# A change to a kernel

A Trainium2 kernel in Tile. Each change is traced through the code before it is run; then its result is given, and at the end why.

## The inputs

From the reference program:

~~~python
D_MODEL = 1024
BATCH = 1
SEQ = 1024
DEPTH = 1
N_META = 16
EPS = 1e-6
N_BRANCH = 4
POOL_WINDOWS = (2, 4, 8, 16)
POOL_GROUP = 64
POOL_W = POOL_GROUP * 4
MLA_HEADS = 8
QK_NOPE = 64
QK_ROPE = 32
V_DIM = 64
Q_RANK = 256
KV_RANK = 128
ROPE_THETA = 10000.0
MLA_W = MLA_HEADS * V_DIM
Q_BLOCK = 128
CONF_W = 256
CONF_K = 31
SC_W = 256
SC_K = 3
IN_SPLITS = (POOL_W, POOL_W,
             Q_RANK, KV_RANK, QK_ROPE, MLA_W,
             2 * CONF_W, CONF_W,
             3 * SC_W, SC_W,
             N_BRANCH * D_MODEL)
IN_W = sum(IN_SPLITS)
N_MEM = 256
D_MIX = D_MODEL
ML_HEADS = 4
ML_DH = D_MIX // 2 // ML_HEADS
ML_W = ML_HEADS * ML_DH
ML_CHUNK = 64
CONV_W = 4
FX_HEADS = 8
FX_DH = (D_MIX - ML_W) // FX_HEADS
FX_W = FX_HEADS * FX_DH
X_HEADS = 4
X_DH = D_MODEL // X_HEADS
D_FF = 4 * D_MODEL
IN_SIZES = (2 * ML_W, ML_W, ML_W, ML_HEADS, ML_HEADS, FX_W, FX_W, FX_W, FX_HEADS)
IN_COLS = 4 * ML_W + 2 * ML_HEADS + 3 * FX_W + FX_HEADS
def setup_inputs(seed=0):
    out = dict(first_inputs(seed))
    for name, value in second_inputs(seed + 1).items():
        if name != "x":
            out[name + "_2"] = value
    return out
def setup_inputs(seed=0):
    import zlib
    import numpy as np
    out = dict(_drawn_inputs(seed))
    spreads = {}
    factors = {'gate_bias': 8.0,
     'q_norm_g': 8.0,
     'kv_norm_g': 8.0,
     'conf_dw_b': 4.3,
     'conf_ln_g': 2.965,
     'conf_ln_b': 7.571,
     'ml_conv_b_2': 8.0,
     'ml_b_i_2': 64.0,
     'ml_b_f_2': 42.072,
     'fx_b_f_2': 34.928,
     'ln_x_2': 6.886,
     'ln_mem_2': 4.911}
    for name, (base, spread) in spreads.items():
        noise = np.random.default_rng([zlib.crc32(name.encode()), seed]).standard_normal(out[name].shape)
        drawn = base * np.exp(spread * noise) if base else spread * noise
        out[name] = __import__('jax').numpy.asarray(drawn.astype(out[name].dtype))
    for name, factor in factors.items():
        out[name] = (out[name] * factor).astype(out[name].dtype)
    return out
~~~

## The kernel

This version passes the check below. Parts that the changes do not touch are left out, as marked.

~~~python
import math
from contextlib import ExitStack
import numpy as np
import concourse.bass as bass
import concourse.tile as tile
from concourse import mybir
from concourse.masks import make_identity
F32 = mybir.dt.float32
F32R = mybir.dt.float32r
BF16 = mybir.dt.bfloat16
AF = mybir.ActivationFunctionType
ALU = mybir.AluOpType
AX = mybir.AxisListType
PSUM = bass.MemoryType.PSUM
DRAM = bass.MemoryType.DRAM
D = 1024
S = 1024
META = 16
L = S + META
EPS = 1e-6
NEG = -1.0e30
SLOTS = {"B": (1056, 38), "S2": (512, 14), "S1": (256, 10), "st": (16, 24), "P": (512, 8)}
PV, PG, CQ, CKV, KR, MG, CA, CGATE, CG, SB, SC, SX, SG, GL = (
    0, 256, 512, 768, 896, 928, 1440, 1696, 1952, 2208, 2464, 2720, 2976, 3232)
MQ, MK, MV, MO, MI, MF, FQ, FK, FV, FF = 0, 512, 1024, 1536, 2048, 2052, 2056, 2568, 3080, 3592
def pieces(n):
    k = -(-n // 512)
    base = (n // k) // 2 * 2
    out, o = [], 0
    for i in range(k):
        w = base if i < k - 1 else n - o
        out.append((o, w))
        o += w
    assert max(w for _, w in out) <= 512
    return out
def weave(main, fill):
    n = 0
    for i, m in enumerate(main):
        m()
        while n * len(main) < (i + 1) * len(fill):
            fill[n]()
            n += 1
    for f in fill[n:]:
        f()
def interleave(a, b):
    s = [((i + 0.5) / len(x), x[i]) for x in (a, b) for i in range(len(x))]
    return [f for _, f in sorted(s, key=lambda t: t[0])]
# ... lines 48 to 50 left out
    def __init__(self, eng, mem):
        self.eng, self.mem = eng, mem
    def __getattr__(self, f):
        fn = getattr(self.eng, f)
        def call(*args, **kw):
            ins = fn(*args, **kw)
            self.mem.touched(ins, args, kw)
            return ins
        return call
class Mem:
    def __init__(self, tc, sb, pp, last):
        self.tc, self.sb, self.pp = tc, sb, pp
        self.last = last
        self.now = 0
        self.owner = {}
        self.use = []
        self.slot_of = []
        self.log = []
        self.free = {c: list(range(n)) for c, (_, n) in SLOTS.items()}
        self.dies = {}
        self.first = {}
        self.pending = {}
        self.ring = 0
        if last is not None:
            for b, t in enumerate(last):
                self.dies.setdefault(t, []).append(b)
    def new(self, cls, dt, nm):
# ... lines 78 to 96 left out
        t = pool.tile([128, w], dt, tag=f"{cls}{s}", bufs=1, name=f"{nm}_{b}")
        self.owner[t.tensor.name] = b
        return t
    def touched(self, ins, args, kw):
# ... lines 101 to 107 left out
        for b in bufs:
# ... lines 109 to 112 left out
            if b in self.pending:
                self.tc.add_manual_dep(i, self.pending.pop(b), mybir.DependencyInfo(
# ... lines 115 to 122 left out
class X:
    def __init__(self, ker, nk, meta=False):
        self.ker, self.nk, self.t = ker, nk, {}
        self.n = (512 + (META if meta else 0), 512)
        self.off = (META if meta else 0, 0)
    def bufs(self, c, b):
        if (c, b) not in self.t:
            self.t[c, b] = tuple(self.ker.R(2 * self.n[c], nm) for nm in ("xh", "xl"))
        return self.t[c, b]
    def get(self, c, k):
        n = self.n[c]
        return tuple(t[:, (k % 2) * n:(k % 2) * n + n] for t in self.bufs(c, k // 2))
    def main(self, c, k):
        return tuple(t[:, self.off[c]:] for t in self.get(c, k))
    def tok(self, t, k):
        return tuple(v[:, 128 * (t % 4):128 * (t % 4) + 128] for v in self.main(t // 4, k))
class Panel:
    def __init__(self, ker, w, c0, x, evac, fin=None):
        self.ker, self.src, self.x, self.evac, self.fin = ker, (w, c0), x, evac, fin
        self.w, self.left = None, 2
    def step(self, c):
        k = self.ker
        if self.w is None:
            self.w = k.wT(*self.src)
        ps = k.ps()
        k.gemm_T(ps, self.w, self.x, c)
        self.evac(slice(512 * c, 512 * c + 512), ps)
        self.left -= 1
        if not self.left and self.fin is not None:
            self.fin()
    def steps(self):
        return [lambda: self.step(0), lambda: self.step(1)]
class Attend:
    def __init__(self, ker, c, scores, v, nm, bias, y, fin=None):
        self.ker, self.c, self.scores, self.v, self.nm, self.bias, self.y, self.fin = (
            ker, c, scores, v, nm, bias, y, fin)
        self.P = []
    def after(self, prev):
        s = [lambda: self.softmax(0), lambda: self.softmax(1)]
        if prev is not None:
            s += prev.rest()
        return s
    def rest(self):
        return [self.transposes, self.values]
    def softmax(self, j):
        k = self.ker
        act, dve, pool = k.act, k.dve, k.pool
        u = 2 * self.c + j
# ... lines 171 to 177 left out
        for i, (o, w) in enumerate(pc):
# ... lines 179 to 181 left out
            if self.bias is not None:
                m = p[:, o:o + w]
            elif i == len(pc) - 1:
                m = k.mask[:, 512 - w:]
            if m is not None:
# ... lines 187 to 190 left out
            pss.append(ps)
        dve.tensor_reduce(out=rs[:, 0:1], in_=mx[:, :len(pc)], axis=AX.X, op=ALU.max, negate=True)
        for i, (o, w) in enumerate(pc):
            act.activation(out=p[:, o:o + w], in_=pss[i], func=AF.Exp, bias=rs[:, 0:1], accum_out=sm[:, i:i + 1])
        if len(pc) > 1:
            dve.tensor_reduce(out=rs[:, 1:2], in_=sm[:, :len(pc)], axis=AX.X, op=ALU.add)
            dve.reciprocal(rs[:, 2:3], rs[:, 1:2])
        else:
# ... lines 199 to 201 left out
    def transposes(self):
        k, c, nm, P = self.ker, self.c, self.nm, self.P
        if nm:
            ps = k.ps()
# ... lines 206 to 210 left out
        for b in range(c + 1):
            th, tl = k.S2(dt=F32R), k.S2(dt=F32R)
            ps = k.ps()
            o = 0
            for kk in (2 * b, 2 * b + 1):
                for j in range(2):
                    if kk > 2 * c + j:
                        continue
                    k.tr(ps[:, o:o + 128], P[j][:, nm + kk * 128:nm + kk * 128 + 128])
                    o += 128
            k.split_ps(th[:, :o], tl[:, :o], ps[:, :o])
            self.PT.append((th[:, :256], tl[:, :256], 0))
            self.PT.append((th[:, 256:o], tl[:, 256:o], 512 - o))
        self.P = None
    def values(self):
        k, c, PT, V = self.ker, self.c, self.PT, self.v()
        ps = k.ps()
        h0, l0, _ = PT[0]
        k.mm(ps[:, :256], V[0], h0, True, False)
        if self.nm:
            k.mm(ps[:, :256], V[8], self.pm[0], False, False)
            k.mm(ps[:, :256], V[8], self.pm[1], False, False)
        for kk in range(1, 2 * c + 2):
            h, l, z = PT[kk]
            k.mm(ps[:, z:256], V[kk], h, False, False)
            k.mm(ps[:, z:256], V[kk], l, False, False)
        k.mm(ps[:, :256], V[0], l0, False, True)
        y = self.y()[:, 256 * c:256 * c + 256]
        t = k.S2()
        k.act.activation(out=t[:64, :256], in_=ps[64:128, :256], func=AF.Copy)
        k.act.activation(out=t[:64, 256:], in_=ps[:64, :256], func=AF.Copy)
        k.pool.tensor_tensor(out=y, in0=t[:64, :256], in1=t[:64, 256:], op=ALU.add)
        if self.fin is not None:
            self.fin()
class OutProj:
    def __init__(self, ker, x, w, resid, save, g, dst, post_g=None):
        self.ker, self.x, self.w, self.resid, self.save, self.g, self.dst = ker, x, w, resid, save, g, dst
        self.post_g, self.o, self.wt, self.done = post_g, {}, {}, set()
    def load(self, half):
        self.wt[half] = self.ker.tok_half(self.w, half)
    def tile(self, t, half):
        if (t, half) in self.done:
            return
        self.done.add((t, half))
        k = self.ker
        if half not in self.wt:
            self.load(half)
        ps = k.tok_tile(self.x, self.wt[half], t)
        if t not in self.o:
            self.o[t] = k.B(nm="o")
        k.act.activation(out=self.o[t][:, 512 * half:512 * half + 512], in_=ps, func=AF.Copy)
    def sums(self, c):
        k, o = self.ker, self.o
        for t in range(4 * c, 4 * c + 4):
            r = k.B(nm="res")
            k.sp.dma_start(r, self.resid[t])
            if self.post_g is not None:
                ss = k.st(1)
                k.sumsq(o[t], ss)
                rs = k.rstd(ss, D)
                k.dve.scalar_tensor_tensor(out=o[t], in0=o[t], scalar=rs, in1=self.gb, op0=ALU.mult, op1=ALU.mult)
            k.dve.tensor_tensor(out=o[t], in0=o[t], in1=r, op=ALU.add)
        return k.norm4([o[t] for t in range(4 * c, 4 * c + 4)], self.save, c)
    def run(self, fill):
        k = self.ker
        if self.post_g is not None:
            self.gb = k.B(nm="gb")
            k.sp.dma_start(self.gb, self.post_g.partition_broadcast(128))
        for t in range(8):
            self.tile(t, 0)
        for t in range(4):
            self.tile(t, 1)
        hn = self.sums(0)
        for t in range(4, 8):
            self.tile(t, 1)
        for f in k.to_T(hn, self.dst, 0, self.g):
            f()
        hn = self.sums(1)
        fill()
        for f in k.to_T(hn, self.dst, 1, self.g):
            f()
class Ker:
    def __init__(self, ctx, tc, a, out, last):
        self.tc, self.nc, self.a, self.out = tc, tc.nc, a, out
        nc = tc.nc
        self.sb = ctx.enter_context(tc.tile_pool(name="sb", bufs=1))
        pp = ctx.enter_context(tc.tile_pool(name="pp", bufs=1, space=PSUM))
        self.dr = ctx.enter_context(tc.tile_pool(name="dr", bufs=1, space=DRAM))
        self.mem = Mem(tc, self.sb, pp, last)
        self.pe, self.act, self.dve, self.pool, self.sp = (
            Eng(e, self.mem) for e in (nc.tensor, nc.scalar, nc.vector, nc.gpsimd, nc.sync))
        self.small = False
        self.lo = self.dve
        self.n = 0
    def name(self, s):
        self.n += 1
        return f"{s}_{self.n}"
    def B(self, dt=F32, w=1024, nm="b"):
        return self.mem.new("B", dt, nm)[:, :w]
    def R(self, w=1024, nm="r"):
        return self.mem.new("B", F32R, nm)[:, :w]
    def S2(self, w=512, dt=F32):
        return self.mem.new("S2", dt, "s2")[:, :w]
    def S1(self, w=256, dt=F32):
        return self.mem.new("S1", dt, "s1")[:, :w]
    def C(self, w, dt=F32, nm="c"):
        nm = self.name(nm)
        return self.sb.tile([128, w], dt, tag=nm, bufs=1, name=nm)
    def st(self, w=16):
        return self.mem.new("st", F32, "st")[:, :w]
    def ps(self):
        return self.mem.new("P", F32, "ps")
    def ws(self):
        return self.mem.new("B", F32, "ws")[:, :1024]
    def wr(self):
        return self.mem.new("B", F32R, "wr")[:, :1024]
    def split_sb(self, hi, lo, src):
        self.pool.tensor_scalar(out=hi, in0=src, scalar1=0.0, scalar2=1.0, op0=ALU.add, op1=ALU.mult)
        self.lo.tensor_tensor(out=lo, in0=src, in1=hi.bitcast(F32), op=ALU.subtract)
    def split_ps(self, hi, lo, src, scale=None):
        if scale is None:
            self.act.activation(out=hi, in_=src, func=AF.Copy)
            self.dve.tensor_tensor(out=lo, in0=src, in1=hi.bitcast(F32), op=ALU.subtract)
        else:
            self.act.activation(out=hi, in_=src, func=AF.Copy, scale=scale)
            self.dve.scalar_tensor_tensor(out=lo, in0=src, scalar=scale, in1=hi.bitcast(F32),
                                          op0=ALU.mult, op1=ALU.subtract)
    def mm(self, out, lhsT, rhs, start, stop):
        self.pe.matmul(out, lhsT, rhs, start=start, stop=stop)
    def mm3(self, out, ah, al, bh, bl, start, stop):
        self.mm(out, ah, bh, start, False)
        self.mm(out, ah, bl, False, False)
        self.mm(out, al, bh, False, stop)
    def tr(self, out, in_):
        p = in_.partition_size() if hasattr(in_, "partition_size") else in_.shape[0]
        self.pe.transpose(out, in_, self.ident[:p, :p])
    def wT(self, w, c0, nk=8, k0=0, n=128):
        m = 512 // n if self.small else 1024 // n
        out = []
        for a in range(0, nk, m):
            b = min(nk - a, m)
            s, h, l = (t[:, :b * n] for t in ((self.ws(), self.wr(), self.wr()) if b * n > 512 else
                                              (self.S2(), self.S2(dt=F32R), self.S2(dt=F32R))))
            self.sp.dma_start(s.rearrange("p (k c) -> p k c", k=b),
                              w[(k0 + a) * 128:(k0 + a + b) * 128, c0:c0 + n].rearrange("(k p) c -> p k c", p=128))
            self.split_sb(h, l, s)
            out += [(h[:, k * n:k * n + n], l[:, k * n:k * n + n]) for k in range(b)]
        return out
    def gemm_T(self, ps, w, x, c, o=0, n=512):
        for k, (wh, wl) in enumerate(w):
            xh, xl = x.get(c, k)
            self.mm3(ps[:, :n], wh, wl, xh[:, o:o + n], xl[:, o:o + n], k == 0, k == len(w) - 1)
    def rstd(self, ss, n, w=1):
        p = ss.shape[0]
        r = self.st(w)[:p]
        self.pool.tensor_scalar(out=r, in0=ss, scalar1=1.0 / n, scalar2=EPS, op0=ALU.mult, op1=ALU.add)
        r2 = self.st(w)[:p]
        self.pool.tensor_tensor(out=r2, in0=r, in1=self.mhalf[:p, :w], op=ALU.pow)
        return r2
    def sumsq(self, src, acc):
        j = self.junk[:src.shape[0], :src.shape[1]]
        self.act.activation(out=j, in_=src, func=AF.Square, accum_out=acc)
    def normalize(self, x):
        ss = self.st(1)
        self.sumsq(x, ss)
        r = self.rstd(ss, D)
        self.dve.tensor_scalar(out=x, in0=x, scalar1=r, scalar2=None, op0=ALU.mult)
    def to_T(self, hn, dst, c, g):
        def step(k):
            ps = self.ps()
            for j in range(4):
                self.tr(ps[:, j * 128:(j + 1) * 128], hn[j][:, k * 128:(k + 1) * 128])
            h, l = dst.main(c, k)
            self.split_ps(h, l, ps, g[:, k:k + 1])
        return [lambda k=k: step(k) for k in range(8)]
    def to_X(self, x):
        d = X(self, len(x))
        for c in range(2):
            for k, t in enumerate(x):
                h, l = d.get(c, k)
                self.split_sb(h, l, t[:, 512 * c:512 * c + 512])
        return d
# ... lines 393 to 418 left out
        for nm in names:
# ... lines 420 to 428 left out
        ps = self.ps()
# ... lines 430 to 432 left out
        for nm, o, r in where:
            self.col[nm] = t[:, o:o + r]
    def block1(self):
        a, act, dve, pool = self.a, self.act, self.dve, self.pool
        w_in = a["w_in"][0]
        hT = self.hT = X(self, 8, True)
        def load(c):
            hn = []
            for j in range(4):
                i = 4 * c + j
                x = self.B(nm="x")
                self.sp.dma_start(x, a["x"][0, i * 128:(i + 1) * 128])
                hn.append(x)
            return hn
# ... lines 447 to 489 left out
        def latent_T(c):
            for b in range(3):
                ps = self.ps()
                for j in range(4):
                    self.tr(ps[:, j * 128:(j + 1) * 128], ln[4 * c + j][:, b * 128:(b + 1) * 128])
                if b < 2:
                    self.split_ps(*cqT.get(c, b), ps, qg[:, b:b + 1])
                else:
                    o = META + 512 * c
                    self.split_ps(ckvT[0][:, o:o + 512], ckvT[1][:, o:o + 512], ps, kg[:, 0:1])
# ... lines 500 to 512 left out
        def meta_latent():
            ps = self.ps()[:META, :160]
            for k in range(8):
                h, l = hT.get(0, k)
                self.mm3(ps, h[:, :META], l[:, :META], wl[k][0][:, 256:], wl[k][1][:, 256:], k == 0, k == 7)
            ss = self.st(1)[:META]
            self.sumsq(ps[:, :128], ss)
# ... lines 520 to 527 left out
        def rope():
# ... lines 529 to 545 left out
                    for j in range(4):
                        o = 64 * (4 * c + j)
                        self.tr(ps[:, j * 128:(j + 1) * 128], kr[:, o:o + 128])
                    n, o = 512, META + 512 * c
                else:
                    self.tr(ps[:, :META], kr[:META, 512:640])
                    n, o = META, 0
                self.split_ps(h[64:, o:o + n], l[64:, o:o + n], ps[64:, :n])
            for e in range(1, 4):
                for d, s in zip(kT[e], kT[0]):
                    pool.tensor_scalar(out=d[64:], in0=s[64:].bitcast(F32), scalar1=0.0, scalar2=1.0, op0=ALU.add,
                                       op1=ALU.mult)
        mgd = self.dram_tiles(4, [128, 1024])
        def gate(f):
            self.sp.dma_start(mgd[f], self.silu_proj(MG + f * 128))
        weave([lambda i=i: latent(i) for i in range(4)], self.to_T(x1, hT, 1, g))
        meta()
        gate(0)
        latent_T(0)
        latent(4)
        latent(5)
        meta_latent()
        latent(6)
        latent(7)
        gate(1)
        latent_T(1)
        rope()
        gate(2)
        gate(3)
        keep = {}
        for key, t in hT.t.items():
            keep[key] = []
            for v in t:
                d = self.dr.tile(list(v.shape), F32, name=(nm := self.name("hs")), tag=nm)
                self.sp.dma_start(d, v.bitcast(F32))
                keep[key].append(d)
        hT = self.hT = X(self, 8, True)
        conf = self.conf_a()
        def reload(c):
            for b in range(4):
                for v, d in zip(hT.bufs(c, b), keep[c, b]):
                    self.pool.dma_start(v, d)
        tail = [lambda: reload(0), lambda: reload(1)] + conf[2]
        y = self.mla(cqT, ckvT, kT, mgd, tail)
        self.branches(y, conf)
    def mla(self, cqT, ckvT, kT, mgd, tail):
        a, act, dve, pool = self.a, self.act, self.dve, self.pool
        w_uq, w_ukv = a["w_uq"][0], a["w_ukv"][0]
        scale = 96.0 ** -0.5
        rq = self.B(nm="rq")
        self.sp.dma_start(rq[64:128], a["rope_q"])
        def pair(p):
            d = {"q": [None, None]}
            hs, vs = slice(0, 128), slice(128, 256)
            def weights():
                s = self.S1()
                for i in range(2):
                    self.sp.dma_start(s[:, 128 * i:128 * i + 128].rearrange("p (h c) -> p h c", h=2),
                                      w_ukv[:, 256 * p:256 * p + 256].rearrange("p (h i c) -> p i h c", h=2, i=2)[:, i])
                d["wkv"] = (self.S1(dt=F32R), self.S1(dt=F32R))
                self.split_sb(*d["wkv"], s)
                s = self.S2()
                s4 = s.rearrange("p (k h c) -> p k h c", k=2, h=2)
                for k in range(2):
                    self.sp.dma_start(s4[:, k, :, :96], w_uq[k * 128:(k + 1) * 128, 192 * p:192 * p + 192]
                                      .rearrange("p (h c) -> p h c", h=2))
                s3 = s.rearrange("p (a c) -> p a c", a=4)
                dve.tensor_copy(s3[:, :, 96:112], s3[:, :, 80:96])
                dve.tensor_copy(s3[:, :, 112:128], s3[:, :, 64:80])
                h, l = self.S2(dt=F32R), self.S2(dt=F32R)
                self.split_sb(h, l, s)
                d["wq"] = tuple(t.rearrange("p (k h c) -> p k h c", k=2, h=2) for t in (h, l))
            def keys(i, o, n):
                wkh, wkl = d["wkv"]
                d["k"] = kT[2 * (p % 2):2 * (p % 2) + 2]
                ps = self.ps()
                self.mm3(ps[:, :n], wkh[:, hs], wkl[:, hs], ckvT[0][:, o:o + n], ckvT[1][:, o:o + n],
                         True, True)
                for e in range(2):
                    self.split_ps(d["k"][e][0][:64, o:o + n], d["k"][e][1][:64, o:o + n], ps[64 * e:64 * e + 64, :n])
            def values(b):
# ... lines 627 to 630 left out
                if b < 2:
                    v = self.R(nm="v").rearrange("p (t c) -> p t c", t=8)
                    for j in range(4):
                        o = META + 128 * (4 * b + j)
                        self.mm3(ps[:, 128 * j:128 * j + 128], ckvT[0][:, o:o + 128], ckvT[1][:, o:o + 128],
                                 wkh[:, vs], wkl[:, vs], True, True)
                    self.split_ps(v[:, :, :64], v[:, :, 64:], ps.rearrange("p (t c) -> p t c", t=8))
                    for e in range(2):
                        d["v"][e] += [v[:, 2 * j + e] for j in range(4)]
                else:
                    v = self.S1(dt=F32R)[:META].rearrange("p (e c) -> p e c", e=2)
                    self.mm3(ps[:META, :128], ckvT[0][:, :META], ckvT[1][:, :META], wkh[:, vs], wkl[:, vs],
                             True, True)
                    self.split_ps(v[:, :, :64], v[:, :, 64:], ps[:META, :128].rearrange("p (e c) -> p e c", e=2))
                    for e in range(2):
                        d["v"][e].append(v[:, e])
            def queries(e, c):
# ... lines 648 to 653 left out
                for k in range(2):
                    self.mm3(ps, wq[0][:, k, e], wq[1][:, k, e], *cqT.get(c, k), k == 0, k == 1)
                act.activation(out=qf[:64, sl], in_=ps[:64], func=AF.Copy, scale=scale)
                dve.tensor_tensor(out=qf[64:, sl], in0=ps[64:], in1=rq[64:, sl], op=ALU.mult)
                if c == 1:
# ... lines 659 to 661 left out
            st = [weights]
            st += [lambda i=i, o=o, n=n: keys(i, o, n) for i, (o, n) in enumerate(pieces(L))]
            st += [lambda b=b: values(b) for b in range(3)]
            st += [lambda e=e, c=c: queries(e, c) for e in range(2) for c in range(2)]
            return st, d
        yd = self.dram_tiles(3, [128, 1024])
        out = X(self, 4)
        def finish(p, y):
# ... lines 670 to 694 left out
                def scores(ps, u, o, w, e=e, d=d):
                    q, k = d["q"][e], d["k"][e]
                    qs = slice(128 * u, 128 * u + 128)
                    self.mm3(ps, q[0][:, qs], q[1][:, qs], k[0][:, o:o + w], k[1][:, o:o + w], True, True)
# ... lines 699 to 718 left out
    def w1(self, c0):
        return self.wT(self.a["w_in"][0], c0)
    def proj(self, c0, full=False, w=None):
        w = w or self.w1(c0)
        if full:
            cut = ((0, 0, 264, 0), (0, 264, 264, 264), (1, 0, 512, 528))
        else:
            cut = ((0, META, 512, 0), (1, 0, 512, 512))
        for c, o, n, dst in cut:
            ps = self.ps()
            self.gemm_T(ps, w, self.hT, c, o, n)
            yield dst, n, ps[:, :n]
    def silu_proj(self, c0, w=None):
        t = self.B(nm="silu")
        for o, n, ps in self.proj(c0, w=w):
            self.act.activation(out=t[:, o:o + n], in_=ps, func=AF.Silu)
        return t
    def branches(self, y, conf):
        a = self.a
        self.acc = [self.B(nm="acc") for _ in range(8)]
        bg = self.conf_conv(conf)
        self.gated(1, y, a["w_out_mla"][0], "set", None)
        y = self.pool_branch()
        self.gated(0, y, a["w_out_pool"][0], "add", bg)
        y = self.sc_branch()
        self.gated(3, y, a["w_out_sc"][0], "add", bg)
        for _ in bg:
            pass
        y = self.conf_b(conf)
        self.m = self.gated(2, y, a["w_out_conf"][0], "last", None)
# ... lines 749 to 775 left out
    def finish(self, y, g):
        for f in range(2):
            self.dve.tensor_tensor(out=y[f], in0=y[f], in1=g[f], op=ALU.mult)
        return self.to_X(y)
# ... lines 780 to 783 left out
        def values(f, w):
            v = self.B(w=L, nm="pv")
            for o, n, ps in self.proj(PV + 128 * f, True, w):
                act.activation(out=v[:, o:o + n], in_=ps, func=AF.Copy)
            return v
# ... lines 789 to 813 left out
        def mix(f, w, x):
            y = self.B(nm="py")
            for c in range(2):
                ps = self.ps()
                sl = slice(512 * c, 512 * c + 512)
                self.mm3(ps, *w, x[0][:, sl], x[1][:, sl], True, True)
                act.activation(out=y[:, sl], in_=ps, func=AF.Copy, scale=ps_col[:, f:f + 1])
            return y
# ... lines 822 to 852 left out
    def conf_a(self):
        y, z = [], []
        cut = ((0, 0, 264, 0), (0, 264, 264, 264), (1, 0, 512, 528))
        def step(f, c0, i):
            if f == 0 and c0 == CGATE and i == 0:
                z.extend(self.B(w=L, nm="cz") for _ in range(2))
            if i == 0:
                step.w = self.wT(self.a["w_in"][0], c0 + 128 * f)
            c, o, n, dst = cut[i]
            ps = self.ps()[:, :n]
            self.gemm_T(ps, step.w, self.hT, c, o, n)
            zz = z[f][:, dst:dst + n]
            if c0 == CGATE:
                self.act.activation(out=zz, in_=ps, func=AF.Tanh, scale=0.5)
            else:
                self.dve.scalar_tensor_tensor(out=zz, in0=zz, scalar=1.0, in1=ps, op0=ALU.add, op1=ALU.mult)
        st = [lambda f=f, c0=c0, i=i: step(f, c0, i) for f in range(2) for c0 in (CGATE, CA) for i in range(3)]
        return y, z, st
    def conf_conv(self, conf):
        dve = self.dve
        y, z = conf[:2]
        y.extend(self.B(nm="cy") for _ in range(2))
# ... lines 875 to 887 left out
    def conf_b(self, conf):
# ... lines 889 to 899 left out
        for c in range(2):
            sl = slice(512 * c, 512 * c + 512)
            ps = self.ps()
            for f in range(2):
                self.mm(ps, self.ones_r, yh[f][:, sl], f == 0, False)
                self.mm(ps, self.ones_r, yl[f][:, sl], False, f == 1)
            act.activation(out=mu[:, sl], in_=ps, func=AF.Copy, scale=1.0 / 256)
        g = [self.silu_proj(CG, wg[0])]
        sq = []
        for f in range(2):
            dve.tensor_tensor(out=y[f], in0=y[f], in1=mu, op=ALU.subtract)
            t = self.B(nm="sq")
            act.activation(out=t, in_=y[f], func=AF.Square)
            h, l = self.R(), self.R()
            self.split_sb(h, l, t)
            sq.append((h, l))
        var = mu
        for c in range(2):
            sl = slice(512 * c, 512 * c + 512)
            ps = self.ps()
            for f in range(2):
                self.mm(ps, self.ones_r, sq[f][0][:, sl], f == 0, False)
                self.mm(ps, self.ones_r, sq[f][1][:, sl], False, f == 1)
            dve.tensor_scalar(out=var[:, sl], in0=ps, scalar1=1.0 / 256, scalar2=EPS, op0=ALU.mult, op1=ALU.add)
        g.append(self.silu_proj(CG + 128, wg[1]))
        act.activation(out=var, in_=var, func=AF.Sqrt)
        dve.reciprocal(var, var)
        for f in range(2):
            dve.tensor_tensor(out=y[f], in0=y[f], in1=var, op=ALU.mult)
            act.activation(out=y[f], in_=y[f], func=AF.Silu, scale=lg[:, f:f + 1], bias=lb[:, f:f + 1])
        return self.finish(y, g)
    def tok_half(self, w, half):
        wt = []
        for k in range(0, 8, 2):
            s = self.ws()
            self.sp.dma_start(s.rearrange("p (k c) -> p k c", k=2),
                              w[k * 128:(k + 2) * 128, 512 * half:512 * half + 512]
                              .rearrange("(k p) c -> p k c", p=128))
            h, l = self.R(nm="wh"), self.R(nm="wl")
            self.split_sb(h, l, s)
            wt += [(h[:, :512], l[:, :512]), (h[:, 512:], l[:, 512:])]
        return wt
    def tok_tile(self, x, wt, t):
        ps = self.ps()
        for k in range(8):
            self.mm3(ps, *x.tok(t, k), *wt[k], k == 0, k == 7)
        return ps
    def norm4(self, x, save, c):
        hn = []
        for j in range(4):
            if save is not None:
                self.sp.dma_start(save[4 * c + j], x[j])
            ss = self.st(1)
            self.sumsq(x[j], ss)
            r = self.rstd(ss, D)
            h = self.B(nm="hn")
            self.dve.tensor_scalar(out=h, in0=x[j], scalar1=r, scalar2=None, op0=ALU.mult)
            hn.append(h)
        return hn
    def dram_tiles(self, n, shape, dt=F32):
        return [self.dr.tile(shape, dt, name=(nm := self.name("dr")), tag=nm) for _ in range(n)]
    def mem_kv(self, part):
        a = self.a
        w = a["w_xkv_2"][0]
        mt = []
        out = self.dram_tiles(2, [128, 1024])
        if part == 0:
            self.mk = out
        else:
            self.mv = out
        def norm():
            hn = []
            for i in range(2):
                x = self.B(nm="mem")
                self.sp.dma_start(x, a["mem_2"][0, i * 128:(i + 1) * 128])
                self.normalize(x)
                hn.append(x)
            g = self.col["ln_mem_2"]
            for k in range(8):
# ... lines 979 to 986 left out
        def keys(f):
            ps = self.ps()
            for k, (wh, wl) in enumerate(self.wT(w, f * 128)):
                self.mm3(ps[:, :256], wh, wl, *mt[k], k == 0, k == 7)
            t = self.S1()
            self.act.activation(out=t, in_=ps[:, :256], func=AF.Copy)
            self.sp.dma_start(self.mk[f // 4][:, 256 * (f % 4):256 * (f % 4) + 256], t)
        pss = []
        def values(half, k):
            if k == 0:
                pss[:] = self.ps(), self.ps()
            for j, (wh, wl) in enumerate(self.wT(w, 1024 + 512 * half, nk=2, k0=k, n=512)):
                for t in range(2):
                    sl = slice(128 * t, 128 * t + 128)
                    self.mm3(pss[t], mt[k + j][0][:, sl], mt[k + j][1][:, sl], wh, wl, k + j == 0, k + j == 7)
            if k == 6:
                for t in range(2):
                    v = self.S2()
                    self.act.activation(out=v, in_=pss[t], func=AF.Copy)
                    self.sp.dma_start(self.mv[t][:, 512 * half:512 * half + 512], v)
        return [norm] + ([lambda f=f: keys(f) for f in range(8)] if part == 0 else
                         [lambda h=h, k=k: values(h, k) for h in range(2) for k in range(0, 8, 2)])
    def gates2(self):
        a, act, dve = self.a, self.act, self.dve
# ... lines 1011 to 1018 left out
        for dst, nm, n in ((0, "ml_b_i_2", 4), (4, "ml_b_f_2", 4), (8, "fx_b_f_2", 8)):
            self.sp.dma_start(b[:, dst:dst + n], a[nm][0].partition_broadcast(128))
        z = self.C(128).rearrange("p (t c) -> p t c", t=8)
        def mul(c):
            ps = self.ps()[:16]
            self.gemm_T(ps, [(wh[:, 16 * k:16 * k + 16], wl[:, 16 * k:16 * k + 16]) for k in range(8)], self.h2, c)
            t = self.S2()[:16]
            act.activation(out=t, in_=ps, func=AF.Copy)
            ps = self.ps()[:, :64]
            for j in range(4):
                self.tr(ps[:, 16 * j:16 * j + 16], t[:, 128 * j:128 * j + 128])
            dve.tensor_tensor(out=z[:, 4 * c:4 * c + 4], in0=ps.rearrange("p (t c) -> p t c", t=4),
                              in1=b.rearrange("p (o c) -> p o c", o=1).to_broadcast([128, 4, 16]), op=ALU.add)
        return mul, lambda: self.gates2_rest(z)
    def gates2_rest(self, z):
        act, dve, pool = self.act, self.dve, self.pool
# ... lines 1035 to 1050 left out
        ps = self.ps()[:, :96]
# ... lines 1052 to 1074 left out
        nm = self.B(nm="gnm")[:4]
# ... lines 1076 to 1078 left out
        ps = self.ps()[:, :32]
# ... lines 1080 to 1090 left out
        def copy(nm):
            def f(sl, ps):
                if nm not in r:
                    r[nm] = self.B(nm="m" + nm)
                act.activation(out=r[nm][:, sl], in_=ps, func=AF.Copy)
            return f
        def gate(sl, ps):
            if "o" not in r:
                r["o"] = self.B(nm="mo")
            o = r["o"][:, sl]
            act.activation(out=o, in_=ps, func=AF.Tanh, scale=0.5)
            pool.tensor_scalar(out=o, in0=o, scalar1=0.5, scalar2=0.5, op0=ALU.mult, op1=ALU.add)
# ... lines 1103 to 1118 left out
        def vals():
            r["V"] = []
            for b in range(2):
                ps = self.ps()
                for j in range(4):
                    t = 4 * b + j
                    self.tr(ps[:, j * 128:(j + 1) * 128], r["v"][:, t * 128:(t + 1) * 128])
                v = self.R(4 * 258, nm="mv").rearrange("p (t c) -> p t c", t=4)
                self.split_ps(v[:, :, :128], v[:, :, 130:], ps.rearrange("p (t c) -> p t c", t=4))
                dve.tensor_copy(v[:, :, 128:130], self.ones_r.bitcast(F32)[:, :8].rearrange("p (t c) -> p t c", t=4))
                r["V"] += [v[:, j] for j in range(4)]
        ps = [Panel(self, w, MQ + 128 * h, self.h2, copy("zq"), lambda: conv("q", h)),
              Panel(self, w, MK + 128 * h, self.h2, copy("zk"), lambda: conv("k", 4 + h)),
              Panel(self, w, MV + 128 * h, self.h2, copy("v")),
              Panel(self, w, MO + 128 * h, self.h2, gate)]
        return ps, vals, r
    def ml_head(self, h, r):
        act, dve, pool = self.act, self.dve, self.pool
        W = {}
        g = {}
        def start():
            mb, me, mo = self.B(nm="mb"), self.B(nm="me"), self.S2()
            self.sp.dma_start(mb, self.negM[h].partition_broadcast(128))
            mb4 = mb.rearrange("p (t c) -> p t c", t=4)
            pool.affine_select(out=me.rearrange("p (t c) -> p t c", t=4), in_=mb4, pattern=[[0, 4], [1, 256]],
                               compare_op=ALU.is_ge, fill=NEG, base=0, channel_multiplier=-1)
            pool.affine_select(out=mo.rearrange("p (t c) -> p t c", t=4), in_=mb4[:, :, 128:],
                               pattern=[[0, 4], [1, 128]], compare_op=ALU.is_ge, fill=NEG, base=0,
                               channel_multiplier=-1)
            g.update(mb=mb, me=me, mo=mo, num=self.B(nm="num"), den=self.st(8))
# ... lines 1149 to 1206 left out
    def ml_out(self, h, num, o):
        dve = self.dve
        g = self.col["ml_norm_2"]
        for b in range(2):
            ps = self.ps()
            for j in range(4):
                t = 4 * b + j
                self.tr(ps[:, j * 128:(j + 1) * 128], num[:, t * 128:(t + 1) * 128])
            sl = slice(512 * b, 512 * b + 512)
            dve.scalar_tensor_tensor(out=o[:, sl], in0=ps, scalar=g[:, h:h + 1], in1=o[:, sl], op0=ALU.mult,
                                     op1=ALU.mult)
        self.sp.dma_start(self.cat[h], o)
    def fx_proj(self, p):
# ... lines 1220 to 1222 left out
        A, Z = slice(0, 64), slice(64, 128)
        def q(sl, ps):
            if "q" not in r:
                r["q"] = [self.R(nm="fq"), self.R(nm="fq")]
            for e, (hp, lp) in enumerate(((A, Z), (Z, A))):
                act.activation(out=r["q"][e][hp, sl], in_=ps[hp], func=AF.Copy, scale=0.125)
                dve.scalar_tensor_tensor(out=r["q"][e][lp, sl], in0=ps[hp], scalar=0.125,
                                         in1=r["q"][e][hp, sl].bitcast(F32), op0=ALU.mult, op1=ALU.subtract)
        def k(sl, ps):
            if "k" not in r:
                r["k"] = [self.R(nm="fk"), self.R(nm="fk")]
                r["kl"] = self.R(nm="fkl")
            for e, (hp, lp) in enumerate(((A, Z), (Z, A))):
                act.activation(out=r["k"][e][hp, sl], in_=ps[hp], func=AF.Copy)
                dve.tensor_tensor(out=r["kl"][hp, sl], in0=ps[hp], in1=r["k"][e][hp, sl].bitcast(F32),
                                  op=ALU.subtract)
                dve.tensor_copy(r["k"][e][lp, sl], r["k"][e][hp, sl].bitcast(F32))
        def v(sl, ps):
            if "vt" not in r:
                r["vt"] = self.B(nm="fvt")
                r["v"] = [[], []]
            act.activation(out=r["vt"][:, sl], in_=ps, func=AF.Copy)
        def vals(b):
            ps = self.ps()
            for j in range(4):
                t = 4 * b + j
                self.tr(ps[:, j * 128:(j + 1) * 128], r["vt"][:, t * 128:(t + 1) * 128])
            t = self.R(nm="fv").rearrange("p (t c) -> p t c", t=8)
            self.split_ps(t[:, :, :64], t[:, :, 64:], ps.rearrange("p (t c) -> p t c", t=8))
            for e in range(2):
                r["v"][e] += [t[:, 2 * j + e] for j in range(4)]
# ... lines 1254 to 1257 left out
    def fx_heads(self, p, r, prev, fin):
# ... lines 1259 to 1261 left out
        def start(e):
            if e == 0:
                y["y"] = self.B(nm="fy")
            y[e] = self.B(nm="ncb")
            self.sp.dma_start(y[e], self.negc[2 * p + e].partition_broadcast(128))
# ... lines 1267 to 1269 left out
            def scores(ps, u, o, w, e=e, hr=hr):
                qs = slice(128 * u, 128 * u + 128)
                self.mm(ps, r["q"][e][:, qs], r["k"][e][:, o:o + w], True, False)
                self.mm(ps, r["q"][e][hr, qs], r["kl"][hr, o:o + w], False, True)
            def bias(u, d, e=e, h=h):
                n = 128 * (u + 1)
                pool.tensor_scalar(out=d, in0=y[e][:, :n], scalar1=self.cs[:, 12 * u + 4 + h:12 * u + 5 + h], scalar2=1.0,
                                   op0=ALU.add, op1=ALU.mult)
                pool.affine_select(out=d[:, n - 128:], in_=d[:, n - 128:], pattern=[[-1, 128]],
                                   compare_op=ALU.is_ge, fill=NEG, base=0, channel_multiplier=1)
# ... lines 1280 to 1285 left out
        return st, prev
    def cross(self, first):
        act, dve, pool = self.act, self.dve, self.pool
        qT = self.xq
# ... lines 1290 to 1320 left out
        def transposes(d):
            d["ph"], d["pl"] = self.R(nm="xph"), self.R(nm="xpl")
            for kt in range(2):
                ps = self.ps()
                for u in range(4):
                    self.tr(ps[:, u * 128:(u + 1) * 128], d["p"][:, 256 * u + 128 * kt:256 * u + 128 * kt + 128])
                sl = slice(512 * kt, 512 * kt + 512)
                self.split_ps(d["ph"][:, sl], d["pl"][:, sl], ps)
        def values(h, c, d):
            for f in range(2):
                ps = self.ps()
                vs = slice(256 * h + 128 * f, 256 * h + 128 * f + 128)
                for kt in range(2):
                    sl = slice(512 * kt, 512 * kt + 512)
                    self.mm3(ps, V[kt][0][:, vs], V[kt][1][:, vs], d["ph"][:, sl], d["pl"][:, sl], kt == 0, kt == 1)
                self.split_ps(*oT.get(c, 2 * h + f), ps)
# ... lines 1337 to 1348 left out
    def xq_panel(self, f):
        t = (self.R(nm="xqh"), self.R(nm="xql"))
        self.xq.append(t)
        return Panel(self, self.a["w_xq_2"][0], 128 * f, self.h3,
                     lambda sl, ps: self.split_ps(t[0][:, sl], t[1][:, sl], ps, 0.0625))
    def ff1_panel(self, f):
        act, dve, pool = self.act, self.dve, self.pool
        h, l = self.R(nm="uh"), self.R(nm="ul")
        def evac(sl, ps):
            e = self.S2()
            act.activation(out=e, in_=ps, func=AF.Relu)
            pool.tensor_tensor(out=e, in0=e, in1=e, op=ALU.mult)
            act.activation(out=h[:, sl], in_=e, func=AF.Copy)
            dve.tensor_tensor(out=l[:, sl], in0=e, in1=h[:, sl].bitcast(F32), op=ALU.subtract)
        return Panel(self, self.a["w_ff1_2"][0], 128 * f, self.h4, evac), (h, l)
    def ffn(self, x, first):
        dve = self.dve
        w2 = self.a["w_ff2_2"][0]
        G = 2
        for b in range(32 // G):
# ... lines 1369 to 1379 left out
            for i in range(G):
# ... lines 1381 to 1384 left out
                self.split_sb(h, l, s)
                wt.append((h, l))
            for t in range(8):
                ts_ = slice(128 * t, 128 * t + 128)
                for half in range(2):
                    hs = slice(512 * half, 512 * half + 512)
                    ps = self.ps()
                    for i in range(G):
                        self.mm3(ps, u[i][0][:, ts_], u[i][1][:, ts_], wt[i][0][:, hs], wt[i][1][:, hs],
                                 i == 0, i == G - 1)
                    dve.tensor_tensor(out=x[t][:, hs], in0=ps, in1=x[t][:, hs], op=ALU.add)
                if b == 32 // G - 1:
                    self.final(x[t], t)
    def final(self, x, t):
        ss = self.st(1)
        self.sumsq(x, ss)
        r = self.rstd(ss, D)
        self.dve.scalar_tensor_tensor(out=x, in0=x, scalar=r, in1=self.lnf, op0=ALU.mult, op1=ALU.mult)
        self.sp.dma_start(self.out[0, t * 128:(t + 1) * 128], x)
    def wr2(self):
        return self.R(nm="w2")
    def run(self):
# ... lines 1407 to 1409 left out
        self.h2 = X(self, 8)
        x1 = self.dram_tiles(8, [128, 1024])
        xin = [a["x"][0, t * 128:(t + 1) * 128] for t in range(8)]
        op = OutProj(self, self.m, a["w_o"][0], xin, x1, self.col["ln1_2"], self.h2, a["post_norm_g"][0])
        mul, rest = self.gates2()
        pn, vals, r = self.ml_proj(0)
        def fill():
            mul(0)
            for q in pn[:3]:
                q.step(0)
        op.run(fill)
        mul(1)
        for q in pn[:3]:
# ... lines 1423 to 1426 left out
        vals()
        self.cat = self.dram_tiles(8, [128, 1024])
        late = []
        for h in range(4):
            self.mem.ring = 6 if h < 3 else 0
            st = self.ml_head(h, r)
            main = st[:2] + late[:1] + st[2:4] + late[1:2] + st[4:6] + late[2:] + st[6:-3]
            late = st[-3:]
            if h < 3:
                pn, vals, r = self.ml_proj(h + 1)
                fill = [f for q in pn for f in q.steps()] + [vals]
            else:
                fill, r = self.fx_proj(0)
            weave(main, fill)
        prev = None
        cat = X(self, 8)
        x2 = self.dram_tiles(8, [128, 1024])
        self.h3 = X(self, 8)
        op = OutProj(self, cat, a["w_out_2"][0], x1, x2, self.col["ln_x_2"], self.h3)
        for p in range(4):
            def fin(c, y, p=p):
                if p < 3:
                    if c == 3:
                        self.sp.dma_start(self.cat[4 + p], y)
                elif c % 2:
                    self.split_sb(*cat.get(c // 2, 7), y[:, 256 * (c - 1):256 * (c + 1)])
            main, prev = self.fx_heads(p, r, prev, fin)
            main = main[:2] + late[:1] + main[2:4] + late[1:2] + main[4:6] + late[2:] + main[6:]
            late = []
            if p < 3:
                fill, r = self.fx_proj(p + 1)
                self.small = True
                weave(main, fill)
                self.small = False
                continue
            def load(c, k):
                s = self.ws()
                n = 2 if k < 6 else 1
                for j in range(n):
                    self.sp.dma_start(s[:, 512 * j:512 * j + 512], self.cat[k + j][:, 512 * c:512 * c + 512])
                if n == 2:
                    self.split_sb(*cat.bufs(c, k // 2), s)
                else:
                    self.split_sb(*cat.get(c, k), s[:, :512])
            main += prev.rest()
            n = len(main) - 7
            self.small = True
            weave(main[:n], [lambda c=c, k=k: load(c, k) for c in range(2) for k in range(0, 8, 2)]
                       + [lambda: op.load(0)])
            self.small = False
            weave(main[n:], [lambda t=t: op.tile(t, 0) for t in range(4)])
        self.xq = []
        first = [None] * 3
        def fill():
            for f in range(3):
                first[f] = self.xq_panel(f)
                first[f].step(0)
        op.run(fill)
        for q in first:
            q.step(1)
        oT, late = self.cross(first)
        self.h4 = X(self, 8)
        op = OutProj(self, oT, a["w_xo_2"][0], x2, None, self.col["ln2_2"], self.h4)
        for f in late:
            f()
        pn = []
        def fill():
            for f in range(2):
                pn.append(self.ff1_panel(f))
                pn[f][0].step(0)
        op.run(fill)
        for q, _ in pn:
            q.step(1)
        self.lnf = self.B(nm="lnf")
        self.sp.dma_start(self.lnf, a["ln_f_2"].partition_broadcast(128))
        self.ffn(op.o, [t for _, t in pn])
def build(tc, a, out, last=None):
    with ExitStack() as ctx:
        k = Ker(ctx, tc, a, out, last)
        k.run()
        if last is None:
            raise Stop(k.mem.use, k.mem.log)
def lifetimes(make):
    try:
        make(None)
    except Stop as e:
        return e.args[0]
_INS = ["x", "meta_tokens", "pre_norm_g", "w_in", "gate_bias", "pool_w", "pool_scale", "w_out_pool", "q_norm_g",
# ... lines 1515 to 1533 left out
def kernel(**inputs):
# ... lines 1535 to 1538 left out
    def make(last):
        nc = _bacc.Bacc("TRN2", target_bir_lowering=False, num_devices=1)
        a = {n: nc.dram_tensor(f"in_{n}_dram", v.shape, mybir.dt.from_np(v.dtype), kind="ExternalInput").ap()
             for n, v in given.items()}
        out = nc.dram_tensor("out_0_dram", (1, S, D), F32, kind="ExternalOutput").ap()
        with tile.TileContext(nc, schedule_with_timeline_sim=True) as tc:
            build(tc, a, out, last)
        return nc
# ... lines 1547 to 1550 left out
~~~

## The check

Each version is built for the chip and then run in the instruction-level simulator with its race detector on. The run must end, and the outputs must be finite and agree with the reference within bounds. A version can fail by a data race, a semaphore race, a deadlock, NaN or inf, wrong values, a read of memory that it has not written, or a refusal by the build. The simulator fills memory that was never written with NaN and refuses most reads of bytes that still belong to an earlier tile. Tile gives a tile its slot at its first write; tiles of one tag take their slots in the order in which the code first writes them, while other ready work may be reordered; a deadlock over slots is found when the kernel is built.

## Change 1, to the kernel above

~~~diff
--- before.py
+++ after.py
@@ -576,15 +576,15 @@
         for key, t in hT.t.items():
             keep[key] = []
             for v in t:
-                d = self.dr.tile(list(v.shape), F32, name=(nm := self.name("hs")), tag=nm)
-                self.sp.dma_start(d, v.bitcast(F32))
+                d = self.dr.tile(list(v.shape), F32R, name=(nm := self.name("hs")), tag=nm)
+                self.sp.dma_start(d, v)
                 keep[key].append(d)
         hT = self.hT = X(self, 8, True)
         conf = self.conf_a()
         def reload(c):
             for b in range(4):
                 for v, d in zip(hT.bufs(c, b), keep[c, b]):
-                    self.pool.dma_start(v, d)
+                    self.sp.dma_start(v, d)
         tail = [lambda: reload(0), lambda: reload(1)] + conf[2]
         y = self.mla(cqT, ckvT, kT, mgd, tail)
         self.branches(y, conf)
~~~

### Trace

1. The diff, hunk by hunk.
 - Store: `d = self.dr.tile(list(v.shape), F32R, ...)` replaces an F32 DRAM tile. Each tile still has its own tag from `self.name("hs")`.
 - Store: `self.sp.dma_start(d, v)` replaces `self.sp.dma_start(d, v.bitcast(F32))`. The source is the SBUF tile of class "B" made by `ker.R`, now read under its own dtype.
 - Reload: `self.sp.dma_start(v, d)` replaces `self.pool.dma_start(v, d)`. The queue moves from GpSimd to SP. The destination is a new class "B" tile of the second `X(self, 8, True)`.

2. Shapes and counts. `X.n` is `(528, 512)` for `meta=True`, so `bufs(0, b)` asks `R(1056)` and `bufs(1, b)` asks `R(1024)`. The keys are c in 0..1 and k//2 in 0..3, which gives 8 keys of two tiles and 16 DRAM tiles. The first is [128, 1056], a middle one such as key (1, 0) is [128, 1024], and the last, key (1, 3), is [128, 1024]. F32R occupies 4 bytes per element as F32 does (`hi.bitcast(F32)` keeps the shape throughout), so each side matches in element count and bytes. Space does not change, and no access leaves its tile.

3. Who writes the source bytes? `to_T(x1, hT, 1, g)` writes c=1 through `split_ps(h, l, ps, ...)`; the corresponding c=0 writes and the writes of the 16 meta columns are in omitted lines. The new store reads the same buffers at the same place in the code, so no first read moves. This place is closed by the unchanged loop `for key, t in hT.t.items()`.

4. Ordering of the reload. Does moving the queue to SP drop a wait? The store to `d` and the load from `d` are both on SP now. The Trainium skill's DMA page states that two DMAs through one queue are not ordered, and that the completion semaphore of the first must be waited on. `d` is a pool tile, whose read-after-write dependency is tracked from its accesses, and the kernel has no hand-written semaphore here. The same tracking serves `mgd`, stored on SP by `gate(f)`. The reload still goes through an `Eng` wrapper, so `self.mem.touched` still runs. No race shows in the printed lines; `touched` itself is partly omitted.

5. Dtypes of the new operands, each DMA in turn. Is an F32R to F32R DMA on SP a plain copy? SP is HWDGE. The Trainium skill's page on DMA bandwidth and descriptors gives cast during DMA to SWDGE (GpSimd) alone, says this is enforced at build time, and adds that a float32r source is read as float32, so a float32r destination always casts. In the store, the source `v` is F32R and is therefore taken as float32, while the destination `d` is F32R. The two differ, so it is a cast, and SP is not allowed to do it.

6. Is `v` really F32R when it reaches the call? `X.bufs` builds it with `self.ker.R(...)`, and `R` is `self.mem.new("B", F32R, nm)[:, :w]`; slicing keeps the dtype, and the bitcast that made the old source F32 is gone. `d` is created with F32R and passed whole. No other line changes either type. The first trip, c=0 and b=0 with a [128, 1056] `xh`, already issues the forbidden form, and all 16 stores do.

7. The reload under the same rule. `v` in `reload` comes from `hT.bufs(c, b)`, F32R again, and `d` is F32R, read as float32. This too is a cast, now on SP, for 8 tiles in `reload(0)` and 8 in `reload(1)`. The old version had F32 to F32R here on `self.pool`, the one queue that may cast, which matches the rule.

8. Cross-check with the other SP transfers. `wT` loads into `self.ws()` or `self.S2()`, both F32, then `split_sb` makes the F32R parts. `tok_half` loads into `ws()`. `self.sp.dma_start(self.cat[h], o)` moves F32 to F32. No printed SP DMA has an F32R destination before the change, so nothing printed shows such a transfer being accepted.

9. Weighing. Space, extents and dependencies show no fault. The store on SP with an F32R destination is certain on any schedule, because it is met while the instruction is being built, before scheduling or simulation. `make(None)`, the first pass for lifetimes, traces the same code and would meet it there. The reload has the same fault but comes later. The forecast is that the build will refuse the kernel at the first `self.sp.dma_start(d, v)`.

Verdict before the run: the build refuses it (chance of passing: 5 in 100).

### Result

The version was refused by the build.

~~~text
ValueError: only gpsimd can initiate dmas that cast (dtypes that differ, or float32r to float32r), but attempted to cast in_=AP(tensor=Tile(name='xh_41_192', shape=VecI64([128, 1056]), dtype=dt.float32r, base_partition=0, manual_sbuf_range=None, manual_base_name=None, donated_from=None), offset=0, ap=[[1056, 128], [1, 1056]], const_val=None, runtime_checks=(), dep_tracking_offset=None) to out=AP(tensor=Tile(name='hs_15_1072', shape=VecI64([128, 1056]), dtype=dt.float32r, base_partition=0, manual_sbuf_range=None, manual_base_name=None, donated_from=None), offset=0, ap=[[1056, 128], [1, 1056]], const_val=None, runtime_checks=(), dep_tracking_offset=None)
  line 1506, in build: k.run()
  line 1409, in run: self.block1()
  line 580, in block1: self.sp.dma_start(d, v)
  line 56, in call: ins = fn(*args, **kw)
~~~

## Trying a fix

Step 5 found this fault. At line 580 the SP store moves `xh_41_192`, [128, 1056] float32r, into `hs_15_1072`, also float32r, which the message counts as a cast; step 7's reload repeats it. Both SP transfers need float32 views; the reloaded operands then need an F32R write.

~~~diff
--- before.py
+++ after.py
@@ -577,6 +577,6 @@
             keep[key] = []
             for v in t:
-                d = self.dr.tile(list(v.shape), F32R, name=(nm := self.name("hs")), tag=nm)
-                self.sp.dma_start(d, v)
+                d = self.dr.tile(list(v.shape), F32R, name=(nm := self.name("hs")), tag=nm)[:, :].bitcast(F32)
+                self.sp.dma_start(d, v.bitcast(F32))
                 keep[key].append(d)
         hT = self.hT = X(self, 8, True)
@@ -585,5 +585,6 @@
             for b in range(4):
                 for v, d in zip(hT.bufs(c, b), keep[c, b]):
-                    self.sp.dma_start(v, d)
+                    self.sp.dma_start(v.bitcast(F32), d)
+                    self.pool.tensor_scalar(out=v, in0=v.bitcast(F32), scalar1=0.0, scalar2=1.0, op0=ALU.add, op1=ALU.mult)
         tail = [lambda: reload(0), lambda: reload(1)] + conf[2]
         y = self.mla(cqT, ckvT, kT, mgd, tail)
~~~

Each of the 16 stores and 16 reloads is now float32 to float32, so SP issues plain copies. The in-place Pool operation is the form that `split_sb` uses and leaves rounded values unchanged, so F32R matmul operands are last written as F32R. No slot is added. The risks are a first write through a bitcast view, a build rule that objects to the float32 DMA writer, and slot waits on SP. Passing is more likely than not. Chance of passing: 66 in 100.

The patched version passed the check.

The run confirms that the build accepts float32 views on SP and that outputs agree; nothing ran on a chip. The patch cures the fault. "the reloaded operands then need an F32R write" is not shown: no run leaves the added `tensor_scalar` out. "is the form that `split_sb` uses" holds for the arithmetic; the printed `split_sb` calls are not in place. The change's bitcast-free store is given up, and Pool still has an instruction per reloaded tile.

## Why change 1 failed

The Trainium skill's DMA page decides the case: a float32r source is read as float32, so a float32r destination always casts, and a cast during DMA is SWDGE work. Float32r on both sides therefore does not make a plain copy.

Before the change, the F32 DRAM tile and `v.bitcast(F32)` made the store float32 to float32, which SP may issue, and `self.pool.dma_start(v, d)` left the F32 to F32R cast to GpSimd.

On a chip. The build refuses this version, so no program exists and nothing reaches a chip.

The trace in hindsight. Step 5 decided it: it applied the float32r rule to a transfer whose two dtypes are equal, and step 6 confirmed from `R` and `X.bufs` that `v` is F32R at the call. The counts hold: 8 keys of two tiles give 16 stores, and each `reload` moves 4 times 2, or 8 tiles. The message settles that the store is met first. The second fault, in step 7, is real by the same rule and was not reached in the refused run; the patched version removes it with float32 views on SP. Step 4 rested partly on left-out lines of `touched`; the refused version never ran that ordering, while the patched version, with its reload on SP, passed the race detector. Whether `make(None)` was the pass that met the refusal, as step 9 says, is not shown by the printed call lines.

To carry over. When a change drops a bitcast or moves a DMA to a queue other than GpSimd's, check the dtype of both ends: a DMA to a float32r destination counts as a cast even from a float32r source, and only GpSimd may issue a DMA that casts.
